# A change to a kernel

A Trainium2 kernel in raw Bass. Each change is traced through the code before it is run; then its result is given, and at the end why.

## The inputs

From the reference program:

~~~python
D_MODEL = 1024
BATCH = 1
SEQ = 256
DEPTH = 2
EPS = 1e-6
M_HEADS = 4
M_DH = D_MODEL // 8
M_W = M_HEADS * M_DH
M_CHUNK = 128
CONV_K = 4
B_HEADS = 8
B_DH = D_MODEL // 16
B_W = B_HEADS * B_DH
MOBA_BLOCK = 256
MOBA_TOPK = 3
MOBA_QCHUNK = 64
C_HEADS = 8
C_DH = D_MODEL // 16
C_VDH = 2 * C_DH
C_W = C_HEADS * C_VDH
C_QBLOCK = 128
PEER_HEADS = 8
PEER_NKEYS = 128
PEER_N = PEER_NKEYS * PEER_NKEYS
PEER_DK = 256
PEER_TOPK = 16
PEER_TOK_CHUNK = 128
IN_EVEN = 4 * M_W + 2 * M_HEADS + 3 * B_W
MIX_EVEN = M_W + B_W
IN_ODD = 4 * C_HEADS * C_DH + C_HEADS * C_VDH
N_EVEN = (DEPTH + 1) // 2
N_ODD = DEPTH // 2
DEPTH_2 = 1
HEAD_DIM = 64
MEM_LEN = 256
GRID_W = 64
NA_HEADS = D_MODEL // (2 * HEAD_DIM)
NA_WIN_ROWS = 8
NA_WIN_COLS = 16
DIL_PAIRS = ((128, 1), (512, 4), (2048, 16))
DIL_GROUPS = len(DIL_PAIRS)
DIL_HEADS_PER_GROUP = D_MODEL // (4 * HEAD_DIM)
DIL_HEADS = DIL_GROUPS * DIL_HEADS_PER_GROUP
DIL_BLOCK = 128
MEM_HEADS = 4
T5_BUCKETS = 32
T5_MAX_DIST = 1024
def setup_inputs(seed=0):
    out = dict(first_inputs(seed))
    for name, value in second_inputs(seed + 1).items():
        if name != "x":
            out[name + "_2"] = value
    return out
def setup_inputs(seed=0):
    import zlib
    import numpy as np
    out = dict(_drawn_inputs(seed))
    spreads = {}
    factors = {'norm_mix_g': 2.987,
     'ev_igate_b': 8.0,
     'ev_mnorm_g': 2.896,
     'ev_qn_g': 3.937,
     'ev_kn_g': 5.23,
     'od_qn_g': 4.071,
     'od_kn_g': 3.066,
     'g_mix_2': 2.908,
     'qk_gain_2': 3.791,
     't5_table_2': 3.173,
     'g_mem_2': 8.0,
     'b_r1_2': 50.44,
     'b_r2_2': 27.112,
     'od_onorm_g': 3.363,
     'na_rpb_2': 5.596,
     'g_ffn_2': 8.0}
    for name, (base, spread) in spreads.items():
        noise = np.random.default_rng([zlib.crc32(name.encode()), seed]).standard_normal(out[name].shape)
        drawn = base * np.exp(spread * noise) if base else spread * noise
        out[name] = jnp.asarray(drawn.astype(out[name].dtype))
    for name, factor in factors.items():
        out[name] = (out[name] * factor).astype(out[name].dtype)
    return out
~~~

## The kernel

This version passes the check below. Parts that the changes do not touch are left out, as marked.

~~~python
import math
from contextlib import ExitStack
import numpy as np
import concourse.bass as bass
from concourse import mybir
F32 = mybir.dt.float32
U32 = mybir.dt.uint32
ALU = mybir.AluOpType
ACT = mybir.ActivationFunctionType
AX = mybir.AxisListType
P = 128
D = 1024
S = 256
T = S // P
KT = D // P
EPS = 1e-6
NEG = -1e30
RING = 4
CH = 512
M_HEADS, M_DH = 4, 128
B_HEADS, C_HEADS, NA_HEADS, MEM_HEADS = 8, 8, 8, 4
DIL_GROUPS, DIL_HPG = 3, 4
DIL_PAIRS = ((128, 1), (512, 4), (2048, 16))
GRID_W, NA_KR, NA_KC = 64, 15, 31
T5_BUCKETS, T5_MAX_DIST = 32, 1024
LAM_INIT = 0.8 - 0.6 * math.exp(-0.3)
PEER_H, NKEYS, TOPK = 8, 128, 16
PEER_N = NKEYS * NKEYS
SLOTS = PEER_H * TOPK
# ... lines 30 to 40 left out
QUADS = N_EXP // QUAD
# ... lines 42 to 44 left out
C_ID, C_DIST, C_MASKT, C_NAM, C_BLK, C_IOTA = 0, 128, 512, 768, 832, 960
# ... lines 46 to 53 left out
G_EVQ, G_EVK, G_ODQ, G_ODK, G_NAQ, G_NAK, G_DLQ, G_DLK, G_MMQ, G_MMK = range(10)
# ... lines 55 to 67 left out
    first = np.clip(qc - 8, 0, GRID_W - 16)
# ... lines 69 to 126 left out
    for c0, z in ((0, 0), (512, 4), (1536, 8), (2048, 12), (2560, 16)):
# ... lines 128 to 143 left out
    units, segs = [], []
# ... lines 145 to 148 left out
        units.append(dict(chunk=chunk, base=base, n=len(parts), first=len(segs)))
        for i, (qt, kt, b, bias, val) in enumerate(parts):
# ... lines 151 to 161 left out
    flat_y, flat_h, work, spare, stat, zero = v["flat_y"], v["flat_h"], v["work"], v["spare"], v["stat"], v["zero"]
    segs = []
    def seg(u, qt, kt, h, bias, val, home, free, low, first=True, last=True):
        b = 64 * (h % 2)
        segs.append(dict(u=u, base=64 * (u % 2), q=zt(qt + h // 2)[b:b + 64, :], k=zt(kt + h // 2)[b:b + 64, :], bias=bias, v=val,
                         home=home, free=free, low=low, first=first, last=last))
    for h in range(NA_HEADS):
        bias = [na_bias[:, h, (2 - 2 * t) * GRID_W:(2 - 2 * t) * GRID_W + S] for t in range(T)]
# ... lines 170 to 185 left out
def program(nc, a, out):
    ctx = ExitStack()
    with ctx:
        ctx.enter_context(nc.allow_non_contiguous_dma(reason="small parameter columns"))
        def sb(name, shape, dt=F32):
            return ctx.enter_context(nc.sbuf_tensor(name, shape, dt))
        def sem(name):
            return ctx.enter_context(nc.semaphore(name))
# ... lines 194 to 198 left out
        hT = sb("hT", [P, KT, S])
        mod = sb("mod", [P, 5 * D])
        arena = sb("arena", [P, 32768])
        ring = arena[:, 0:RING * KT * CH].rearrange("p (r n) -> p r n", r=RING)
        zbuf = arena[:, 16384:24576]
        tk = arena[:, 24576:30720]
        work = arena[:, 30720:32768]
# ... lines 206 to 215 left out
        small = sb("small", [P, 64])
        nmax = sb("nmax", [P, 8])
        den = sb("den", [P, 8])
# ... lines 219 to 225 left out
        ident = cst[:, C_ID:C_ID + P]
# ... lines 227 to 261 left out
        gp = ctx.enter_context(nc.psum_tensor("gp", [P, 2, 512], F32))
        sp_ = ctx.enter_context(nc.psum_tensor("scores", [P, 2, 512], F32))
        tp = ctx.enter_context(nc.psum_tensor("turned", [P, 2, 512], F32))
# ... lines 265 to 271 left out
        w_landed = [sem(f"w_landed{i}") for i in range(RING)]
        d_inv = sem("d_inv")
        gemm_done = sem("gemm_done")
        gemm_moved = sem("gemm_moved")
# ... lines 276 to 280 left out
        turn_done = sem("turn_done")
        turn_moved = sem("turn_moved")
# ... lines 283 to 287 left out
        qk_done = sem("qk_done")
        s_done = sem("s_done")
        s_read = sem("s_read")
        m_done = sem("m_done")
        e_done = sem("e_done")
        t_done = sem("t_done")
        t_moved = sem("t_moved")
        o_done = sem("o_done")
        o_read = sem("o_read")
# ... lines 297 to 312 left out
        mm_arg = sem("ml_arg")
# ... lines 314 to 316 left out
        mm_read = sem("ml_read")
        em_ready = sem("em_ready")
        sig_done = sem("sig_done")
        ml_normed = sem("ml_normed")
        hn_sq = sem("hn_sq")
        hn_rt = sem("hn_rt")
        keys_in = sem("keys_in")
        scale_ready = sem("scale_ready")
# ... lines 325 to 368 left out
        lam_in = sem("lam_in")
# ... lines 370 to 405 left out
        phase_slots = {}
        for n, (name, _, _) in enumerate(slots):
            phase_slots.setdefault(name, []).append(n)
        mix_slots = phase_slots["mix"]
        vec_slots = sorted(phase_slots["vec"] + mix_slots)
        turns_of = dict(ada=(2, 0, 3, 1), vec=(2, 3), lead=(0, 1), last=(2, 3, 1, 0))
        place, before, use, taken, held = [], [], [], {}, [0] * RING
# ... lines 413 to 432 left out
        group_of = {grp: g for g, grp in enumerate(order)}
# ... lines 434 to 437 left out
        def group_end(n):
            return group_of[n, len(slots[n][2]) - 1] + 1
        def blocks_weighed(i):
            return i + 1 - sum(k < i for k in MIX_VECS)
        def slot_free(engine, n):
            if n in mix_slots:
                engine.wait_ge(gemm_done, group_of[n, 0] + 1)
            elif n in vec_slots:
                engine.wait_ge(acc_done, blocks_weighed(vec_slots.index(n)))
            else:
                engine.wait_ge(gemm_done, group_end(n))
# ... lines 449 to 461 left out
        stat = tk[:, 5888:6144]
        zero = tk[:, 5632:5632 + S]
# ... lines 464 to 471 stand in the diff
        den_last = stat[:, 64:96]
# ... lines 473 to 484 stand in the diff
            i = u if u < NA_HEADS else u + 2 * DIL_HPG
            return last_segs[i]["home"][:, t * S:(t + 1) * S]
        def last_low(u, t):
            if NA_HEADS <= u < NA_HEADS + DIL_HPG:
                c = 48 + 2 * (u - NA_HEADS) + t
                return stat[:, c:c + 1]
# ... lines 491 to 503 stand in the diff
            return op[:, 1, :] if stage_name == "moba" else (sp_[:, 0, :], sp_[:, 1, :], op[:, 0, :])[b]
        def norm_scale(b):
            return (work[:, 1024:1536], work[:, 1536:2048], work[:, 0:512])[b]
        qk_base, qk_bank, n = {}, {}, 0
        for s_name in ("moba", "block2"):
            qk_base[s_name] = n
            qk_bank[s_name] = n // 4
            n += len(QK[s_name])
        sub = tk[:, 0:2048].rearrange("p (u c n) -> p u c n", u=PEER_H, c=2)
# ... lines 513 to 521 left out
        keys = picks[:, 1024:1280].rearrange("p (c n) -> p c n", c=2)
# ... lines 523 to 536 left out
        for u, first in ((4, 9), (5, 25), (6, 61), (7, 77)):
# ... lines 538 to 546 left out
        mo_sig = tk[:, 1536:2560].rearrange("p (t n) -> p t n", t=T)
        mnorm = tk[:, 2560:3072]
# ... lines 549 to 572 left out
        earlier = gvec[:, P:2 * P]
# ... lines 574 to 689 left out
        def _(pool):
            own = [0]
            def link(ins):
                own[0] += 1
                ins.then_inc(pool_own, 1)
                pool.wait_ge(pool_own, own[0])
            def load_gain(n, src):
                if n >= 1:
# ... lines 698 to 714 stand in the diff
                    u = sg["u"]
                    pool.wait_ge(d_inv, U0 + u + 1)
                    rows = sg["home"].rearrange("p (t n) -> p t n", t=T)
                    inv = den_last[:, 2 * u:2 * u + 2].unsqueeze(2).to_broadcast([P, T, S])
                    pool.tensor_tensor(rows, rows, inv, ALU.mult).then_inc(scale_ready, 1)
# ... lines 720 to 737 left out
            pool.wait_ge(bias_w, 64)
            pool.dma_start(mnorm, bass.AP(tensor=a["ev_mnorm_g"].tensor, offset=0, ap=[[0, P], [1, 512]])).then_inc(lam_in, 16)
# ... lines 740 to 746 stand in the diff
            pool.dma_start(rbias[:, 4:36], bass.AP(tensor=a["b_r2_2"].tensor, offset=0, ap=[[0, P], [1, 32]])).then_inc(r_in, 16)
            for n in range(PICKS):
# ... lines 749 to 777 left out
        def _(pe):
            def project(name, part=slice(None), tile=None):
# ... lines 780 to 844 left out
            turned = [0]
            def turn(src, halves=2):
                for t in range(T):
                    turn_rows(src[:, t, :], halves)
            def turn_rows(rows, halves=2):
                for b in range(halves):
                    n = turned[0]
                    if n >= 2:
                        pe.wait_ge(turn_moved, n - 1)
                    for c in range(4):
                        k = 4 * b + c
                        mm = pe.transpose(tp[:, n % 2, c * P:(c + 1) * P], rows[:, k * P:(k + 1) * P], ident)
                    mm.then_inc(turn_done, 1)
                    turned[0] += 1
# ... lines 859 to 876 left out
            def hT_ready():
                pe.wait_ge(turn_moved, turned[0])
# ... lines 879 to 883 left out
            def head_spread(stage_name, i):
                b, j = divmod(i, 4)
                if j == 0:
                    pe.wait_ge(qk_inv, qk_bank[stage_name] + b + 1)
                if i >= 2:
                    pe.wait_ge(qk_done, qk_base[stage_name] + i - 1)
                for half in range(2):
                    r = 32 * j + 16 * half
                    mm = pe.matmul(tp[64 * half:64 * (half + 1), i % 2, :], ident[:, r:r + 1].to_broadcast([P, 64]),
                                   norm_scale(b), start=True, stop=True)
                mm.then_inc(qk_spread, 1)
# ... lines 895 to 905 left out
            def last_scores(p):
                n0 = qk_base["block2"]
# ... lines 908 to 931 left out
            def last_values(p):
                for i in (2 * p, 2 * p + 1):
# ... lines 934 to 938 left out
                    for c in range(T):
                        rows, c0 = sg["v"]
# ... lines 941 to 970 left out
            def last_attention():
# ... lines 972 to 983 left out
                last_scores(11)
                for p in range(6, 12):
# ... lines 986 to 1037 stand in the diff
                    project("mix", slice(k, k + 1), tile=j)
            def gates():
                for k in range(KT):
                    for part in range(2):
                        mm = pe.matmul(sp_[32 * part:32 * part + 4, part, 0:S], gate_w[:, k, 4 * part:4 * part + 4], hT[:, k, :],
# ... lines 1043 to 1052 left out
            def mlstm():
                pe.wait_ge(silu_done, 8)
                pe.wait_ge(gates_c, 1)
                def scores(hh):
                    if hh >= 2:
                        pe.wait_ge(mm_p, hh - 1)
                        pe.wait_ge(mm_arg, hh - 1)
                    q, k = zt(hh), zt(4 + hh)
                    pe.matmul(tp[:, hh % 2, 0:S], ident[0:4, hh:hh + 1].to_broadcast([4, P]), NM_,
                              start=True, stop=True).then_inc(mm_b, 1)
                    pe.matmul(sp_[:, hh % 2, 0:S], k[:, 0:P], q, start=True, stop=True)
                    pe.matmul(sp_[:, hh % 2, S:S + P], k[:, P:S], q[:, P:S], start=True, stop=True).then_inc(mm_s, 1)
                mix(0)
                scores(0)
# ... lines 1067 to 1073 stand in the diff
                    if hh >= 2:
                        pe.wait_ge(mm_read, hh - 1)
                    pt = ml_p[:, hh % 2, :]
                    o = op[:, hh % 2, :]
                    for rhs, c0, w in ((None, 0, P), (ones1, S, 1)):
                        for t in range(T):
                            for u in range(t + 1):
                                r = ones1[:, 0:1] if rhs is not None else zn[:, u, P * hh:P * (hh + 1)]
# ... lines 1082 to 1088 stand in the diff
                else:
                    pe.wait_ge(loaded, 16 * (NLOADS + 1))
                for c in range(2):
                    mm = pe.transpose(sp_[:, 1, c * P:(c + 1) * P], keys[:, c, :], ident)
# ... lines 1093 to 1314 left out
            for m in range(7):
# ... lines 1316 to 1325 left out
                project("vec", slice(*VEC_PARTS[m]))
            for i in range(len(QK["moba"])):
# ... lines 1328 to 1343 stand in the diff
            hT_ready()
            turn_keys(0)
            for m in range(RING):
                project("wq0", slice(m, m + 1))
                if m == 0:
                    project("vec", slice(14, 16))
                pe.wait_ge(gemm_moved, group_of[phase_slots["wq0"][m], 0] + 1)
# ... lines 1351 to 1362 left out
            pe.wait_ge(o_read, 12)
# ... lines 1364 to 1406 left out
            def first(p):
# ... lines 1408 to 1513 left out
        def _(act):
            own = [0]
            def link(ins):
                own[0] += 1
                ins.then_inc(act_own, 1)
                act.wait_ge(act_own, own[0])
            def move(name, part=slice(None), tile=None):
                for n in phase_slots[name][part]:
                    for i, grp in enumerate(slots[n][2]):
# ... lines 1523 to 1527 left out
                        if grp[0] == "part":
                            dst = (mix_part if name == "mix" else ada_part)[grp[1] % 2]
                        elif grp[0] == "quarters":
                            dst = mod[:, grp[1] * CH:(grp[1] + 1) * CH]
                        elif grp[0] == "sum":
                            _, l, m = grp
                            dst = mod[:, m * CH:(m + 1) * CH] if m < 10 else g2[:, l, (m - 10) * CH:(m - 9) * CH]
                        elif grp[0] in ("row", "fold"):
                            r = 32 * (grp[2] % 4)
                            dst, bank = ada_rows[r:r + 1, grp[2] // 4, :], bank[r:r + 1, :]
                        elif grp[0] == "cols":
                            dst = zt2(grp[2])
                        elif grp[0] == "tile0":
                            dst = zbuf[:, grp[2] * S:(grp[2] + 4) * S].rearrange("p (c n) -> p c n", c=4)[:, :, 0:P]
                            bank = bank.rearrange("p (c n) -> p c n", c=4)
                        elif grp[0] == "tile1":
                            dst = chunks(grp[3], grp[2])[:, :, P:S]
                            bank = bank[:, 0:grp[2] * P].rearrange("p (c n) -> p c n", c=grp[2])
                        elif grp[0] == "rows1":
                            dst, bank = zn[:, 1, grp[2]:grp[2] + S], bank[:, 0:S]
                        else:
                            buf, c0 = grp[2]
                            dst = (zn if buf == "zn" else y)[:, grp[1], c0:c0 + CH]
                        act.activation(dst, bank, ACT.Copy).then_inc(gemm_moved, 1)
            turned = [0]
            def move_turned(halves=2):
                for t in range(T):
                    move_turned_rows(t, halves)
            def move_turned_rows(t, halves=2):
                for b in range(halves):
                    n = turned[0]
                    act.wait_ge(turn_done, n + 1)
                    act.activation(hT[:, 4 * b:4 * b + 4, t * P:(t + 1) * P],
                                   tp[:, n % 2, :].rearrange("p (c n) -> p c n", c=4), ACT.Copy).then_inc(turn_moved, 1)
                    turned[0] += 1
# ... lines 1563 to 1565 left out
            def head_square(stage_name, i):
                n0 = qk_base[stage_name]
# ... lines 1568 to 1595 left out
            def last_exp(u):
                if NA_HEADS <= u < NA_HEADS + DIL_HPG:
                    act.wait_ge(m_done, U0 + u - NA_HEADS + 1)
                else:
                    act.wait_ge(s_read, B0 + (u if u < NA_HEADS else u + 2 * DIL_HPG) + 1)
                for t in range(T):
                    lp = last_logits(u, t)
                    k = 2 * u + t
                    ins = act.activation(lp, lp, ACT.Exp, scale=-1.0, bias=last_low(u, t), accum_out=den_last[:, k:k + 1])
                ins.then_inc(e_done, 1)
            def last_moved(p):
                for i in (2 * p, 2 * p + 1):
                    act.wait_ge(t_done, B0 + i + 1)
                    if i >= 4:
                        act.wait_ge(o_done, B0 + i - 3)
                    act.activation(turned_last[i % 4], tp[:, i % 2, :], ACT.Copy).then_inc(t_moved, 1)
            def last_attention():
# ... lines 1613 to 1616 left out
                for p, units in ((4, (10,)), (5, (11,)), (6, (12, 13)), (7, (14, 15))):
                    last_moved(p)
                    for u in units:
# ... lines 1620 to 1653 stand in the diff
                    ins = act.activation(dst, sp_[32 * part:32 * part + 4, part, 0:S], ACT.Identity,
                                         bias=cst[32 * part:32 * part + 4, C_GATEB + c:C_GATEB + c + 1])
                ins.then_inc(gates_f, 1)
            def gates_rest():
                act.wait_ge(gates_e, 1)
                link(act.activation(E_, A_, ACT.Exp, scale=-1.0))
                act.activation(E_, E_, ACT.Ln, bias=ones1[0:4, 0:1]).then_inc(gates_l, 1)
            def gates_out():
                act.wait_ge(gates_e, 2)
                act.activation(EM_, EM_, ACT.Exp, scale=-1.0).then_inc(em_ready, 1)
            def move_gates():
                act.wait_ge(gates_t, 1)
                act.activation(small[:, 0:16], tp[:, 0, 0:16], ACT.Copy).then_inc(gates_c, 1)
            def silu(c):
                act.wait_ge(conv_done, c + 1)
                act.activation(zt(c), work[:, (c % CONVS) * S:(c % CONVS + 1) * S], ACT.Silu).then_inc(silu_done, 1)
            def mix(i):
                if i < len(MIX_ORDER):
                    k, j = MIX_ORDER[i]
                    move("mix", slice(k, k + 1), tile=j)
            def mlstm():
                act.wait_ge(gates_c, 1)
                for hh in range(M_HEADS):
                    if hh != 1:
                        mix((0, 0, 2, 4)[hh])
                    act.wait_ge(mm_arg, hh + 1)
                    arg = ml_arg[:, hh % 2, :]
                    act.activation(arg[:, 0:S], arg[:, 0:S], ACT.Exp, bias=ml_cols[:, 0, 0, hh:hh + 1])
# ... lines 1682 to 1692 stand in the diff
            def move_scores(l, t, head):
                n = scores_of(l, t, head)
# ... lines 1695 to 1698 left out
                act.activation(sub[:, head:head + w, :, :], sp_[:, n % 2, 0:w * S].rearrange("p (u c n) -> p u c n", u=w, c=2),
                               ACT.Copy).then_inc(sub_moved, 1)
            def exp_scores(u):
                act.wait_ge(top_ready, u + 1)
                part = gate[:, col(TOPK * u):col(TOPK * u) + TOPK]
                act.activation(part, part, ACT.Exp).then_inc(gate_e, 1)
# ... lines 1705 to 1748 left out
            def move_turned_tile(t, first, shifted):
                for b in range(2):
                    act.wait_ge(d_turned, first + b + 1)
                    dst = hT[:, 4 * b:4 * b + 4, t * P:(t + 1) * P]
# ... lines 1753 to 1799 left out
            def second_layer(t):
                base = SLOTS * (t + 1)
# ... lines 1802 to 1839 left out
            def half_square(t, b, added, n):
                act.wait_ge(added, n)
                act.activation(h[:, t, b * CH:(b + 1) * CH], x[:, t, b * CH:(b + 1) * CH], ACT.Square,
                               accum_out=small[:, 46 + b:47 + b]).then_inc(sumsq, 1)
# ... lines 1844 to 1888 left out
                    for c in range(4 * m - 4, 4 * m):
                        silu(c)
# ... lines 1891 to 1897 stand in the diff
            move("vec", slice(12, 14))
            move_turned_rows(0)
            act.wait_ge(lam_s, 1)
            act.activation(small[:, 42:44], small[:, 40:42], ACT.Exp).then_inc(lam_e, 1)
# ... lines 1902 to 1975 left out
            last = QUADS - 1
# ... lines 1977 to 1987 left out
        def _(v):
            own = [0]
            def link(ins):
                own[0] += 1
                ins.then_inc(dve, 1)
                v.wait_ge(dve, own[0])
            def input_norm():
# ... lines 1995 to 2005 left out
                for half in range(2):
                    c = slice(half * CH, (half + 1) * CH)
                    v.wait_ge(gemm_moved, group_end(phase_slots["ada"][half]))
# ... lines 2009 to 2012 left out
                for half in range(2):
                    c = slice(half * CH, (half + 1) * CH)
                    v.wait_ge(gemm_moved, group_end(phase_slots["ada"][2 + half]))
# ... lines 2016 to 2019 left out
            def modrow(i):
                return mod[:, i * D:(i + 1) * D]
# ... lines 2022 to 2032 stand in the diff
                v.scalar_tensor_tensor(out=zt2(c), in0=zt2(c), scalar=gains[:, g:g + 1], in1=tp[:, i % 2, :],
                                       op0=ALU.mult, op1=ALU.mult).then_inc(qk_done, 1)
            def last_bias(p):
                for i in (2 * p, 2 * p + 1):
                    sg = last_segs[i]
                    v.wait_ge(s_done, B0 + i + 1)
                    if sg["free"]:
                        v.wait_ge(t_done, B0 + sg["free"])
# ... lines 2041 to 2043 left out
                    ins.then_inc(s_read, 1)
            def last_min(pair):
                v.wait_ge(s_read, B0 + 14 + 6 * pair)
                for h in (2 * pair, 2 * pair + 1):
                    parts = stat[:, 16 + 6 * h:22 + 6 * h].rearrange("p (t g) -> p t g", t=T)
                    v.tensor_reduce(stat[:, 48 + 2 * h:50 + 2 * h], parts, AX.X, ALU.min).then_inc(m_done, 1)
            def last_inverse(*units):
                for u in units:
                    v.wait_ge(e_done, U0 + u + 1)
                    v.reciprocal(den_last[:, 2 * u:2 * u + 2], den_last[:, 2 * u:2 * u + 2]).then_inc(d_inv, 1)
# ... lines 2054 to 2056 left out
            def last_attention():
# ... lines 2058 to 2098 left out
                last_inverse(12, 13, 14, 15)
                last_out(5, 9)
# ... lines 2101 to 2147 stand in the diff
                w = ring[:, place[n], :].rearrange("p (k c) -> p k c", k=KT)
                acc = weighed_w[i]
                if 4 <= i < 12:
                    v.wait_ge(gemm_done, group_end(vec_slots[i - 4]))
                v.wait_ge(w_landed[place[n]], 16 * (use[n] + 1))
                link(v.tensor_scalar(acc, w[:, 0, :], cact[:, 0:1], None, ALU.mult))
                link(v.scalar_tensor_tensor(out=acc[0:24, :], in0=ada_b[:, :], scalar=ident[0:24, 12 * l + m:12 * l + m + 1],
# ... lines 2155 to 2203 left out
            def mlstm():
# ... lines 2205 to 2212 left out
                def weights(hh):
                    arg = ml_arg[:, hh % 2, :]
                    pt = ml_p[:, hh % 2, :]
# ... lines 2216 to 2221 left out
                def divide(hh):
# ... lines 2223 to 2232 left out
                    v.sem_inc(mm_read, 1)
# ... lines 2234 to 2236 left out
                head_inverse("moba", 0)
# ... lines 2238 to 2240 left out
                weights(2)
                log_weights(3)
# ... lines 2243 to 2268 stand in the diff
                v.tensor_tensor(x[:, t, :], x[:, t, :], y[:, t, :], ALU.add).then_inc(x_ready, 1)
                v.wait_ge(x_ready, t + 1)
            def first_norm(t):
                v.wait_ge(d_root, t + 1)
                v.wait_ge(gvec_in, 16 * 2)
                link(v.reciprocal(small[:, 22:23], small[:, 21:22]))
# ... lines 2275 to 2292 left out
            def topk(l, t, u, stage):
                unit = PEER_H * (2 * l + t) + u
                c0 = col(TOPK * unit)
# ... lines 2296 to 2510 left out
            def memory_rows():
# ... lines 2512 to 2524 left out
                for t in range(T):
# ... lines 2526 to 2529 left out
                    v.sem_inc(h_ready, 1)
# ... lines 2531 to 2538 left out
            for g in (G_EVQ, G_ODQ, G_NAQ, G_DLQ, G_MMQ):
                link(v.tensor_scalar(gains[:, g:g + 1], gains[:, g:g + 1], 0.125, None, ALU.mult))
            input_norm()
# ... lines 2542 to 2548 stand in the diff
            first_residual(0)
            sum_of_squares(0)
# ... lines 2551 to 2553 left out
            v.sem_inc(lam_s, 1)
# ... lines 2555 to 2564 left out
            v.wait_ge(gemm_done, group_end(vec_slots[VECS - 1]))
# ... lines 2566 to 2786 left out
~~~

## The check

Each version is built for the chip and then run in the instruction-level simulator with its race detector on. The run must end, and the outputs must be finite and agree with the reference within bounds. A version can fail by a data race, a semaphore race, a deadlock, NaN or inf, wrong values, a read of memory that it has not written, or a refusal by the build. The simulator fills memory that was never written with NaN and refuses most reads of bytes that still belong to an earlier tile.

## Change 1, to the kernel above

~~~diff
--- before.py
+++ after.py
@@ -464,8 +464,8 @@
         views = dict(zt=zt, zn=zn, memv=memv, dist=dist, dil_bias=dil_bias, na_bias=na_bias, flat_y=flat_y, flat_h=flat_h, work=work,
                      spare=mod[:, 2048:5120], stat=stat, zero=zero)
         att = {"moba": attention_segments("moba", views)}
-        seg_base, unit_base = {"moba": 0}, {"moba": 0}
-        LAG = {"moba": 3}
+        causal = att["moba"][1]
+        causal_home = [work[:, CH * j:CH * (j + 1)] for j in range(4)] + [tk[:, CH * j:CH * (j + 1)] for j in range(3)] + [work[:, 0:CH]]
         last_segs, wide = last_segments(views)
         B0, U0 = len(att["moba"][1]), len(att["moba"][0])
         turned_last = [tk[:, 4608:5120], tk[:, 5120:5632], work[:, 2 * CH:3 * CH], work[:, 3 * CH:4 * CH]]
@@ -473,12 +473,9 @@
         CONVS = 6
         weighed_w = [flat_y[:, CH * (i - 18):CH * (i - 17)] if i >= 18 else flat_h[:, CH * ((i + (i >= 16) * 2) % 4):CH * ((i + (i >= 16) * 2) % 4 + 1)]
                      for i in range(VECS)]
-        logits = {"moba": [work[:, CH * i:CH * (i + 1)] for i in range(4)]}
-        turned_p = {"moba": [y[:, t, CH:2 * CH] for t in range(T)]}
-        def logit(stage_name, sg, j, t):
-            return logits[stage_name][j % 4][:, t * S:t * S + sg["keys"][t]]
-        def unit_logits(stage_name, u, t=None):
-            return logits[stage_name][units_of(stage_name)[u]["first"] % 4][:, t * S:t * S + (t + 1) * P]
+        turned_p = [y[:, t, CH:2 * CH] for t in range(T)]
+        def causal_logits(j, t):
+            return causal_home[j][:, t * S:t * S + (t + 1) * P]
         def last_logits(u, t):
             if NA_HEADS <= u < NA_HEADS + DIL_HPG:
                 return wide[u - NA_HEADS].rearrange("p (g t n) -> p t g n", t=T, n=S)[:, t]
@@ -491,13 +488,7 @@
             return last_segs[u if u < NA_HEADS else u + 2 * DIL_HPG]["low"][t]
         def last_bank(i):
             return (sp_ if i < 8 or i // 2 % 2 else gp)[:, i % 2, :]
-        def score_bank(j):
-            return (sp_, gp)[j // 2 % 2][:, j % 2, :]
-        def units_of(stage_name):
-            return att[stage_name][0]
-        def logit_slots(stage_name):
-            return 4
-        QK = {"moba": [(8, G_EVQ), (10, G_EVQ), (12, G_EVK), (14, G_EVK)],
+        QK = {"moba": [(8, G_EVQ), (12, G_EVK), (10, G_EVQ), (14, G_EVK)],
               "block2": [(0, G_NAQ), (2, G_NAQ), (4, G_NAK), (6, G_NAK), (8, G_DLQ), (10, G_DLQ), (12, G_DLQ),
                          (14, G_DLK), (16, G_DLK), (18, G_DLK), (20, G_MMQ), (22, G_MMK)]}
         def norm_bank(stage_name, b):
@@ -698,17 +689,20 @@
                     pool.wait_ge(gvec_used, T * n)
                 row = bass.AP(tensor=src.tensor, offset=src.offset, ap=[[0, P], [1, D]])
                 pool.dma_start(gvec[:], row).then_inc(gvec_in, 16)
-            def divide_rows(stage_name):
-                units, segs = att[stage_name]
-                u0 = unit_base[stage_name]
-                for i, sg in enumerate(segs):
-                    u = sg["u"]
-                    if sg["first"]:
-                        pool.wait_ge(d_inv, u0 + u + 1)
-                    inv = den[:, 2 * (u % 4):2 * (u % 4) + 2]
+            def gate_and_square():
+                pool.wait_ge(sig_done, 1)
+                pool.wait_ge(lam_in, 48)
+                pool.tensor_tensor(mo_sig, mo_sig, mnorm.unsqueeze(1).to_broadcast([P, T, CH]), ALU.mult).then_inc(sig_done, 1)
+                pool.wait_ge(mm_read, M_HEADS)
+                for t in range(T):
+                    pool.tensor_tensor(h[:, t, 0:CH], y[:, t, 0:CH], y[:, t, 0:CH], ALU.mult).then_inc(hn_sq, 1)
+            def divide_causal():
+                for j in range(len(causal)):
+                    pool.wait_ge(d_inv, j + 1)
                     for t in range(T):
-                        rows = logit(stage_name, sg, i, t)
-                        ins = pool.tensor_tensor(rows, rows, inv[:, t:t + 1].to_broadcast([P, sg["keys"][t]]), ALU.mult)
+                        rows = causal_logits(j, t)
+                        k = 2 * (j % 4) + t
+                        ins = pool.tensor_tensor(rows, rows, den[:, k:k + 1].to_broadcast([P, (t + 1) * P]), ALU.mult)
                     ins.then_inc(scale_ready, 1)
             def divide_last():
                 for sg in last_segs:
@@ -740,7 +734,8 @@
             pool.dma_start(lam_rows[:], bass.AP(tensor=a["od_lam"].tensor, offset=0, ap=[[0, P], [64, 4], [1, 64]])).then_inc(lam_in, 16)
             pool.dma_start(onorm, bass.AP(tensor=a["od_onorm_g"].tensor, offset=0, ap=[[0, P], [1, P]])).then_inc(lam_in, 16)
             load_gain(1, a["norm_ffn_g"][0])
-            divide_rows("moba")
+            gate_and_square()
+            divide_causal()
             pool.wait_ge(y_ready, 1)
             pool.dma_start(keys, a["peer_keys"][0].rearrange("c n d -> n c d")).then_inc(keys_in, 16)
             pool.dma_start(rbias[:, 0:4], bass.AP(tensor=a["b_r1_2"].tensor, offset=0, ap=[[0, P], [1, 4]])).then_inc(r_in, 16)
@@ -986,52 +981,77 @@
                     last_turn(p)
                     last_values(p - 1)
                 last_values(11)
-            def attention(stage_name):
-                units, segs = att[stage_name]
-                b0 = seg_base[stage_name]
-                u0 = unit_base[stage_name]
-                lag = LAG[stage_name]
-                def scores(j):
-                    sg = segs[j]
-                    if j >= 4:
-                        pe.wait_ge(s_read, b0 + j - 3)
+            def causal_scores(p):
+                pe.wait_ge(qk_done, 2 if p < 2 else 4)
+                for j in (2 * p, 2 * p + 1):
+                    sg = causal[j]
+                    if j >= 2:
+                        pe.wait_ge(s_read, j - 1)
                     for t in range(T):
-                        mm = pe.matmul(score_bank(j)[:, t * S:t * S + sg["keys"][t]], sg["q"][:, t * P:(t + 1) * P],
-                                       sg["k"][:, 0:sg["keys"][t]], start=True, stop=True)
+                        mm = pe.matmul(sp_[:, j % 2, t * S:t * S + (t + 1) * P], sg["q"][:, t * P:(t + 1) * P], sg["k"][:, 0:(t + 1) * P],
+                                       start=True, stop=True)
                     mm.then_inc(s_done, 1)
-                def turn_weights(i):
-                    sg = segs[i]
-                    pe.wait_ge(scale_ready, b0 + i + 1)
-                    if i >= 2:
-                        pe.wait_ge(t_moved, b0 + i - 1)
+            def causal_turn(p):
+                for j in (2 * p, 2 * p + 1):
+                    pe.wait_ge(scale_ready, j + 1)
+                    if j >= 2:
+                        pe.wait_ge(t_moved, j - 1)
+                    else:
+                        pe.wait_ge(qk_done, 4)
                     for c in range(T):
-                        for t in range(T):
-                            if c * P < sg["keys"][t]:
-                                mm = pe.transpose(tp[:, i % 2, c * S + t * P:c * S + (t + 1) * P],
-                                                  logit(stage_name, sg, i, t)[:, c * P:(c + 1) * P], ident)
+                        for t in range(c, T):
+                            mm = pe.transpose(tp[:, j % 2, c * S + t * P:c * S + (t + 1) * P],
+                                              causal_logits(j, t)[:, c * P:(c + 1) * P], ident)
                     mm.then_inc(t_done, 1)
-                def sum_values(i):
-                    sg = segs[i]
-                    un = units[sg["u"]]
-                    pe.wait_ge(t_moved, b0 + i + 1)
-                    if sg["first"] and sg["u"] >= 4:
-                        pe.wait_ge(o_read, (u0 + sg["u"]) // 2 - 1)
+            def causal_values(p):
+                for j in (2 * p, 2 * p + 1):
+                    pe.wait_ge(t_moved, j + 1)
+                    if p >= 2:
+                        pe.wait_ge(o_read, p - 1)
+                    rows, c0 = causal[j]["v"]
+                    base = 64 * (j % 2)
                     for c in range(T):
-                        q0 = 0 if c * P < sg["keys"][0] else P
-                        rows, c0 = sg["v"]
-                        mm = pe.matmul(op[un["base"]:un["base"] + 64, sg["u"] // 2 % 2, q0:S], rows[:, c, c0:c0 + 64],
-                                       turned_p[stage_name][i % 2][:, c * S + q0:(c + 1) * S],
-                                       start=sg["first"] and c == 0, stop=sg["last"] and c == T - 1, skip_group_check=True)
+                        mm = pe.matmul(op[base:base + 64, p % 2, c * P:S], rows[:, c, c0:c0 + 64], turned_p[j % 2][:, c * S + c * P:(c + 1) * S],
+                                       start=c == 0, stop=c == T - 1, skip_group_check=True)
                     mm.then_inc(o_done, 1)
-                for j in range(0, len(segs) + lag + 3, 2):
-                    for do, first in ((scores, j), (turn_weights, j - lag), (sum_values, j - lag - 2)):
-                        for i in (first, first + 1):
-                            if 0 <= i < len(segs):
-                                do(i)
-                    if stage_name == "moba" and j - lag == len(segs) - 1:
-                        pe.wait_ge(ml_normed, 1)
-                        pe.wait_ge(t_moved, b0 + len(segs))
-                        turn(y, 1)
+            def turn_memory_out(t):
+                pe.wait_ge(ml_normed, t + 1)
+                pe.wait_ge(t_moved, 3 + 3 * t)
+                turn_rows(y[:, t, :], 1)
+            def out0_tile0(m, k0, k1):
+                n = phase_slots["out0"][m]
+                g = group_of[n, 0]
+                w = ring[:, place[n], :].rearrange("p (k c) -> p k c", k=KT)
+                if k0 == 0:
+                    pe.wait_ge(w_landed[place[n]], 16 * (use[n] + 1))
+                    pe.wait_ge(gemm_moved, g - 1)
+                for k in range(k0, k1):
+                    mm = pe.matmul(gp[:, g % 2, :], hT[:, k, 0:P], w[:, k, :], start=k == 0, stop=k == KT - 1)
+                if k1 == KT:
+                    mm.then_inc(gemm_done, 1)
+            def causal_attention():
+                causal_scores(0)
+                mix(6)
+                head_spread("moba", 2)
+                head_spread("moba", 3)
+                causal_scores(1)
+                mix(7)
+                causal_turn(0)
+                causal_scores(2)
+                causal_values(0)
+                causal_turn(1)
+                turn_memory_out(0)
+                causal_scores(3)
+                causal_values(1)
+                hT_ready()
+                out0_tile0(0, 0, 4)
+                causal_turn(2)
+                out0_tile0(1, 0, 4)
+                causal_values(2)
+                turn_memory_out(1)
+                pe.wait_ge(turn_moved, turned[0] - 1)
+                causal_turn(3)
+                causal_values(3)
             def mix(i):
                 if i < len(MIX_ORDER):
                     k, j = MIX_ORDER[i]
@@ -1067,7 +1087,11 @@
                 for hh in range(M_HEADS):
                     if hh + 1 < M_HEADS:
                         scores(hh + 1)
-                    mix(2 * hh + 1)
+                        mix(2 * hh + 1)
+                    else:
+                        pe.wait_ge(mm_arg, M_HEADS)
+                        head_spread("moba", 0)
+                        head_spread("moba", 1)
                     pe.wait_ge(mm_p, hh + 1)
                     if hh == 1:
                         pe.wait_ge(qk_root, 1)
@@ -1082,7 +1106,8 @@
                                 mm = pe.matmul(o[:, c0 + t * w:c0 + (t + 1) * w], pt[:, (t + u) * P:(t + u + 1) * P], r,
                                                start=u == 0, stop=u == t)
                     mm.then_inc(mm_o, 1)
-                    mix(2 * hh + 2)
+                    if hh < 2:
+                        mix(2 * hh + 2)
             def turn_keys(l):
                 if l == 0:
                     pe.wait_ge(keys_in, 16)
@@ -1328,16 +1353,12 @@
                 head_sum("moba", i)
             project("vec", slice(10, 12))
             mlstm()
-            pe.wait_ge(mm_arg, M_HEADS)
-            for i in range(len(QK["moba"])):
-                head_spread("moba", i)
-            pe.wait_ge(qk_done, len(QK["moba"]))
-            pe.wait_ge(gemm_moved, group_end(mix_slots[-1]))
-            attention("moba")
+            causal_attention()
             hT_ready()
             pe.wait_ge(o_read, 4)
-            for t in range(T):
-                project("out0", tile=t)
+            out0_tile0(0, 4, 8)
+            out0_tile0(1, 4, 8)
+            project("out0", tile=1)
             project("vec", slice(12, 14))
             pe.wait_ge(h_ready, T + 1)
             turn_rows(h[:, 0, :])
@@ -1620,34 +1641,37 @@
                         last_exp(u)
                 for p in range(8, 12):
                     last_moved(p)
-            def attention(stage_name):
-                units, segs = att[stage_name]
-                b0 = seg_base[stage_name]
-                u0 = unit_base[stage_name]
-                lag = LAG[stage_name]
-                for j in range(len(segs) + lag):
-                    i = j - lag
-                    if 0 <= i < len(segs):
-                        q0 = 0 if segs[i]["keys"][0] == S else P
-                        act.wait_ge(t_done, b0 + i + 1)
-                        if i >= 2:
-                            act.wait_ge(o_done, b0 + i - 1)
-                        pt = turned_p[stage_name][i % 2]
-                        if q0:
-                            act.activation(pt[:, 0:S], tp[:, i % 2, 0:S], ACT.Copy)
-                            act.activation(pt[:, S + P:2 * S], tp[:, i % 2, S + P:2 * S], ACT.Copy).then_inc(t_moved, 1)
-                        else:
-                            act.activation(pt, tp[:, i % 2, :], ACT.Copy).then_inc(t_moved, 1)
-                    if j < len(segs) and segs[j]["last"]:
-                        u = segs[j]["u"]
-                        act.wait_ge(m_done, u0 + u + 1)
-                        for t in range(T):
-                            lp = unit_logits(stage_name, u, t)
-                            k = 2 * (u % 4) + t
-                            ins = act.activation(lp, lp, ACT.Exp, bias=nmax[:, k:k + 1], accum_out=den[:, k:k + 1])
-                        ins.then_inc(e_done, 1)
-                if stage_name == "moba":
-                    move_turned(1)
+            def causal_exp(*units):
+                for u in units:
+                    act.wait_ge(m_done, u + 1)
+                    for t in range(T):
+                        lp = causal_logits(u, t)
+                        k = 2 * (u % 4) + t
+                        ins = act.activation(lp, lp, ACT.Exp, bias=nmax[:, k:k + 1], accum_out=den[:, k:k + 1])
+                    ins.then_inc(e_done, 1)
+            def causal_moved(p):
+                for j in (2 * p, 2 * p + 1):
+                    act.wait_ge(t_done, j + 1)
+                    if j >= 2:
+                        act.wait_ge(o_done, j - 1)
+                    pt = turned_p[j % 2]
+                    act.activation(pt[:, 0:S], tp[:, j % 2, 0:S], ACT.Copy)
+                    act.activation(pt[:, S + P:2 * S], tp[:, j % 2, S + P:2 * S], ACT.Copy).then_inc(t_moved, 1)
+            def causal_attention():
+                causal_exp(0, 1)
+                mix(6)
+                act.wait_ge(hn_sq, 3)
+                act.activation(small[:, 32:40], small[:, 24:32], ACT.Sqrt).then_inc(hn_rt, 1)
+                mix(7)
+                causal_moved(0)
+                causal_exp(2, 3)
+                causal_moved(1)
+                causal_exp(4, 5)
+                move_turned_rows(0, 1)
+                causal_moved(2)
+                causal_exp(6, 7)
+                move_turned_rows(1, 1)
+                causal_moved(3)
             def gates_in():
                 act.wait_ge(gates_mm, 1)
                 for part, (dst, c) in enumerate(((I_, 0), (F_, 1))):
@@ -1682,11 +1706,7 @@
                     act.activation(arg[:, S:S + P], arg[:, S:S + P], ACT.Exp, bias=ml_cols[:, 0, 1, hh:hh + 1]).then_inc(mm_exp, 1)
                     if hh:
                         mix((0, 1, 3, 5)[hh])
-                mix(6)
-                mix(7)
                 act.activation(mo_sig, zn[:, :, 512:1024], ACT.Sigmoid).then_inc(sig_done, 1)
-                act.wait_ge(hn_sq, 1)
-                act.activation(small[:, 32:40], small[:, 24:32], ACT.Sqrt).then_inc(hn_rt, 1)
             def move_keys(l):
                 act.wait_ge(keys_t, l + 1)
                 act.activation(keysT, sp_[:, 1, 0:S].rearrange("p (c n) -> p c n", c=2), ACT.Copy).then_inc(keys_m, 1)
@@ -1891,7 +1911,7 @@
             head_norms("moba")
             move("vec", slice(10, 12))
             mlstm()
-            attention("moba")
+            causal_attention()
             move("out0", tile=0)
             tile_root(0)
             move("out0", tile=1)
@@ -2022,11 +2042,6 @@
             def head_inverse(stage_name, b):
                 v.wait_ge(qk_root, qk_bank[stage_name] + b + 1)
                 v.reciprocal(norm_scale(b), norm_scale(b)).then_inc(qk_inv, 1)
-            def head_scales(stage_name):
-                q = QK[stage_name]
-                n0 = qk_base[stage_name]
-                for i in range(len(q)):
-                    head_scale(stage_name, i)
             def head_scale(stage_name, i):
                 c, g = QK[stage_name][i]
                 v.wait_ge(qk_spread, qk_base[stage_name] + i + 1)
@@ -2101,47 +2116,50 @@
                 last_out(6, 10)
                 last_out(7, 11)
                 v.wait_ge(o_read, U0 // 2 + 8)
-            def attention(stage_name):
-                units, segs = att[stage_name]
-                b0 = seg_base[stage_name]
-                u0 = unit_base[stage_name]
-                lag = LAG[stage_name]
-                nslots = logit_slots(stage_name)
-                for j in range(len(segs) + lag + 2):
-                    if stage_name == "moba" and j == len(segs):
-                        mlstm_scale()
-                    if j < len(segs):
-                        sg = segs[j]
-                        v.wait_ge(s_done, b0 + j + 1)
-                        if j >= nslots:
-                            v.wait_ge(t_done, b0 + j - nslots + 1)
-                        for t in range(T):
-                            dst = logit(stage_name, sg, j, t)
-                            sc = score_bank(j)[:, t * S:t * S + sg["keys"][t]]
-                            ins = v.scalar_tensor_tensor(out=dst, in0=sg["bias"][1][t], scalar=sg["bias"][2], in1=sc,
-                                                         op0=ALU.mult, op1=ALU.add)
-                        ins.then_inc(s_read, 1)
-                        if sg["last"]:
-                            u = sg["u"]
-                            k = 2 * (u % 4)
-                            v.wait_ge(s_read, b0 + j + 1)
-                            if u >= 4:
-                                v.wait_ge(scale_ready, b0 + units[u - 4]["first"] + units[u - 4]["n"])
-                            for t in range(T):
-                                ins = v.tensor_reduce(nmax[:, k + t:k + t + 1], unit_logits(stage_name, u, t), AX.X, ALU.max, negate=True)
-                            ins.then_inc(m_done, 1)
-                    i = j - 1
-                    if 0 <= i < len(segs) and segs[i]["last"]:
-                        u = segs[i]["u"]
-                        d = den[:, 2 * (u % 4):2 * (u % 4) + 2]
-                        v.wait_ge(e_done, u0 + u + 1)
-                        v.reciprocal(d, d).then_inc(d_inv, 1)
-                    i = j - lag - 2
-                    if i >= 0 and segs[i]["last"] and segs[i]["u"] % 2 == 1:
-                        u = segs[i]["u"]
-                        v.wait_ge(o_done, b0 + i + 1)
-                        v.tensor_copy(hT[:, units[u]["chunk"], :], op[:, u // 2 % 2, 0:S]).then_inc(o_read, 1)
-                v.wait_ge(o_read, (u0 + len(units)) // 2)
+            def causal_bias(p):
+                for j in (2 * p, 2 * p + 1):
+                    bias = causal[j]["bias"]
+                    k = 2 * (j % 4)
+                    v.wait_ge(s_done, j + 1)
+                    if j == 7:
+                        v.wait_ge(t_done, 1)
+                    for t in range(T):
+                        ins = v.scalar_tensor_tensor(out=causal_logits(j, t), in0=bias[1][t], scalar=bias[2],
+                                                     in1=sp_[:, j % 2, t * S:t * S + (t + 1) * P], op0=ALU.mult, op1=ALU.add)
+                    ins.then_inc(s_read, 1)
+                    v.wait_ge(s_read, j + 1)
+                    if j >= 4:
+                        v.wait_ge(scale_ready, j - 3)
+                    for t in range(T):
+                        ins = v.tensor_reduce(nmax[:, k + t:k + t + 1], causal_logits(j, t), AX.X, ALU.max, negate=True)
+                    ins.then_inc(m_done, 1)
+            def causal_inverse(*units):
+                for u in units:
+                    d = den[:, 2 * (u % 4):2 * (u % 4) + 2]
+                    v.wait_ge(e_done, u + 1)
+                    v.reciprocal(d, d).then_inc(d_inv, 1)
+            def causal_out(p):
+                v.wait_ge(o_done, 2 * p + 2)
+                v.tensor_copy(hT[:, 4 + p, :], op[:, p % 2, 0:S]).then_inc(o_read, 1)
+            def causal_attention():
+                causal_bias(0)
+                head_scale("moba", 2)
+                head_scale("moba", 3)
+                causal_inverse(0, 1)
+                memory_squares()
+                causal_bias(1)
+                memory_scale(0)
+                causal_inverse(2, 3)
+                causal_bias(2)
+                causal_out(0)
+                memory_scale(1)
+                causal_inverse(4, 5)
+                causal_out(1)
+                causal_bias(3)
+                causal_inverse(6, 7)
+                causal_out(2)
+                causal_out(3)
+                v.wait_ge(o_read, 4)
             def weigh(i):
                 n = vec_slots[i]
                 _, l, m = slots[n][2][0]
@@ -2243,26 +2261,27 @@
                 divide(1)
                 weights(3)
                 divide(2)
+                head_scale("moba", 0)
+                head_scale("moba", 1)
                 divide(3)
-                head_scales("moba")
-                yh = y[:, :, 0:512].rearrange("p t (h n) -> p t h n", h=M_HEADS)
+            def memory_squares():
                 sq = h[:, :, 0:512].rearrange("p t (h n) -> p t h n", h=M_HEADS)
                 for t in range(T):
-                    link(v.tensor_tensor(sq[:, t], yh[:, t], yh[:, t], ALU.mult))
-                    link(v.tensor_reduce(small[:, 24 + t * M_HEADS:24 + (t + 1) * M_HEADS], sq[:, t], AX.X, ALU.add))
+                    v.wait_ge(hn_sq, t + 1)
+                    ins = v.tensor_reduce(small[:, 24 + t * M_HEADS:24 + (t + 1) * M_HEADS], sq[:, t], AX.X, ALU.add)
+                link(ins)
                 v.tensor_scalar(small[:, 24:32], small[:, 24:32], 1.0 / M_DH, EPS, ALU.mult, ALU.add).then_inc(hn_sq, 1)
-            def mlstm_scale():
-                yh = y[:, :, 0:512].rearrange("p t (h n) -> p t h n", h=M_HEADS)
-                v.wait_ge(hn_rt, 1)
-                link(v.reciprocal(small[:, 32:40], small[:, 32:40]))
-                r = small[:, 32:40].rearrange("p (t h) -> p t h", t=T)
-                v.wait_ge(sig_done, 1)
-                v.wait_ge(lam_in, 48)
-                for t in range(T):
-                    link(v.tensor_tensor(yh[:, t], yh[:, t], r[:, t, :].unsqueeze(2).to_broadcast([P, M_HEADS, M_DH]), ALU.mult))
-                    link(v.tensor_tensor(y[:, t, 0:512], y[:, t, 0:512], mnorm, ALU.mult))
-                    link(v.tensor_tensor(y[:, t, 0:512], y[:, t, 0:512], mo_sig[:, t, :], ALU.mult))
-                v.sem_inc(ml_normed, 1)
+            def memory_scale(t):
+                if t == 0:
+                    v.wait_ge(hn_rt, 1)
+                    link(v.reciprocal(small[:, 32:40], small[:, 32:40]))
+                    v.wait_ge(sig_done, 2)
+                for hh in range(M_HEADS):
+                    rows = y[:, t, P * hh:P * (hh + 1)]
+                    k = 32 + M_HEADS * t + hh
+                    ins = v.scalar_tensor_tensor(out=rows, in0=rows, scalar=small[:, k:k + 1], in1=mo_sig[:, t, P * hh:P * (hh + 1)],
+                                                 op0=ALU.mult, op1=ALU.mult)
+                ins.then_inc(ml_normed, 1)
             def first_residual(t):
                 v.wait_ge(gemm_moved, group_of[phase_slots["out0"][-1], t] + 1)
                 link(v.tensor_tensor(y[:, t, :], y[:, t, :], modrow(2), ALU.mult))
@@ -2542,7 +2561,7 @@
             weigh_and_gate()
             v.wait_ge(gemm_moved, last_group["in0"])
             mlstm()
-            attention("moba")
+            causal_attention()
             v.sem_inc(y_ready, 1)
             for i in range(16, 18):
                 weigh(i)
~~~

### Trace

1. Hunks in order.
- Setup: `causal`, `causal_home` (work slots 0-3, tk slots 0-2, work slot 0), `turned_p`, `causal_logits`; `score_bank` goes; `QK["moba"]` is reordered to 8, 12, 10, 14.
- Pool: `gate_and_square` (`mo_sig`, `mnorm`, `h`, `hn_sq`, `sig_done`) and `divide_causal`.
- PE: `causal_*`, `turn_memory_out`, `out0_tile0`; `mlstm` drops mix(6) to mix(8) and takes spreads 0 and 1; the main line changes.
- ACT: `causal_exp`, `causal_moved`, `causal_attention`; mix(6), mix(7) and the sqrt move.
- DVE: `causal_bias`, `causal_inverse`, `causal_out`, `memory_squares`, `memory_scale`; `mlstm` takes scales 0 and 1.

2. Homes. `work` is tk-adjacent arena columns 30720:32768, four slots of 512. `norm_scale(0)` is `work[:, 1024:1536]`, which is slot 2. Spreads read it as the moving operand. Does logit 2 overwrite it early? `causal_bias(1)` writes slot 2 after `head_scale("moba", 3)`, which waits `qk_spread` 4, so spreads 2 and 3 have finished. Closed by `v.wait_ge(qk_spread, qk_base[stage_name] + i + 1)`. Slots 0 and 1 are written in `causal_bias(0)`; conv scratch there was consumed by silu, and `pe.wait_ge(silu_done, 8)` precedes mlstm matmuls that precede DVE's scales.

3. tk slots 0-2 are tk 0:1536. `mo_sig` is tk 1536:2560 and `mnorm` tk 2560:3072, so slots end exactly where `mo_sig` begins. What else lives in tk 0:1536 (`sub`, perhaps `ml_arg`, `ml_p`) is partly left out. `sub` is written later by `move_scores`. `keys` is `picks[:, 1024:1280]`, placement unseen; its DMA follows `y_ready`, as before. If `ml_arg` or `ml_p` were there, slots 4-6 are written from `causal_bias(2)`, after `s_done` 5, later on PE's in-order queue than all mlstm matmuls. ACT's exps there were complete through `mm_exp`. No clash shows.

4. Scores. Units go two to a chunk: head 0 uses q tile 8, k tile 12; heads 0-3 use tiles 8, 9 and 12, 13. Each QK entry covers a pair (`zt2(c)`, 512 columns), so entries 0 and 1 cover heads 0-3, matching `pe.wait_ge(qk_done, 2 if p < 2 else 4)`. `head_scale` increments `qk_done` in index order. The gains move with their tiles. Do the norm rows move too? `head_square`, `head_sum` take i from `QK[stage_name]` and row `32*j` follows i, so the same index governs both.

5. `head_spread` 0 writes tp bank 0. mlstm `scores(hh)` wrote `tp[:, hh % 2]`, read under `mm_arg`. `pe.wait_ge(mm_arg, M_HEADS)` precedes the spreads. Spread 2 waits qk_done 1, spread 3 waits 2. In DVE order, head_scale 0 and 1 follow `divide(2)`. `divide(2)` needs `mm_o` 3. On PE at hh=3, spreads 0, 1 come after hh=2's `mm_o`. DVE then scales, then `divide(3)`, which needs PE hh=3: `mm_p` 4 from `weights(3)`, earlier on DVE, and `mm_read` 2 from `divide(1)`. No cycle.

6. `causal_scores(0)` writes sp_ banks 0 and 1. mlstm's scores of hh=2,3 were in sp_; who read them? `weights` reads before `mm_p`; PE waited `mm_p` 4 before hh=3's values. Closed. j=0 and 1 use separate banks; j=2 waits `s_read` 1. Both PE writes and DVE reads are ordered.

7. mix. The order on PE is mix(0); 1,2 at hh=0; 3,4 at hh=1; 5 at hh=2; then 6, 7. ACT: hh=0 gives `(0,0,2,4)[0]` = 0; hh=1 only 1; hh=2 gives 2 and 3; hh=3 gives 4 and 5; then 6 after `causal_exp(0, 1)` and 7. PE's mix uses gp, with two banks; mix(n) waits for gemm_moved of n-2. PE's mix(6) needs move 4, at ACT hh=3 before its exp waits `mm_arg` 4, fine. ACT's causal_exp(0,1) needs m_done 2, from causal_bias(0), needing s_done 2 issued before mix(6). Mix(7) needs move 5. No cycle.
   What does mix feed? `MIX_ORDER` and `mix_part` are in left-out lines; formerly the PE waited `gemm_moved >= group_end(mix_slots[-1])` before attention, so mix results feed something attention reads. Names show `zn` values and `mo_sig`'s input `zn[:, :, 512:1024]`? `move("mix")` with grp "part" goes to `mix_part`, as adaLN partials; slots are freed as vec slots, and `MIX_VECS` removes them from weighing. So mix looks like modulation for vec, or other kinds.

8. Are causal values from zn written before? `rows, c0 = causal[j]["v"]` names a left-out buffer. The in0 wait `v.wait_ge(gemm_moved, last_group["in0"])` precedes DVE's mlstm, so in0 outputs are settled before any PE wait on DVE's mlstm or causal work is met. Closed for in0.

9. Sqrt handshake. `hn_sq` now counts 2 Pool squares and 1 DVE: 3. DVE waits t+1. Pool's two squares post in order; each waits `mm_read` 4. `v.sem_inc(mm_read, 1)` comes after `divide` lines left out; are y writes complete? The printed `sem_inc` follows a presumably linked write. ACT waits 3 before the sqrt; DVE's third inc follows `link(ins)`. The two reduces write different columns; link waits on the second's completion only, which in-order DVE implies the first. Pool's square inc t=0 then t=1 on the same engine. The Trainium skill's GPSIMD page says the eight cores do not synchronise between consecutive instructions, but an instruction's semaphore fires when all cores are done, and core order is FIFO, so counts order.
   The square reads y columns 0:512 and writes h 0:512. h is also `flat_h`, whose weighing scratch `weighed_w` i<18 uses; squares were placed in h before by DVE, ordered by DVE's own waits. Now Pool writes. Pool's wait `mm_read` 4 comes from DVE after all earlier weighs. Later DVE h writes (weigh 16-17) follow memory_squares. Closed.

10. `sig_done`: ACT increments to 1 at the end of mlstm, Pool to 2; Pool's waits on 1, and DVE waits 2. Single increments in a chain. `lam_in` 48 is three DMAs, all issued earlier on Pool; the previous code waited on 48 too. Does Pool stall before `gate_and_square`? `load_gain(1, ...)` precedes; it waits `gvec_used >= T`, as it did before `divide_rows`. That is an already-passing order.
   ACT's sigmoid reads zn 512:1024 and writes `mo_sig` (tk 1536:2560) at the end of mlstm, as before.

11. Deadlock run. Pool: gate, squares, then divides 0.. Pool waits `mm_read` 4, DVE's divide(3). DVE then causal_bias(0), head_scale 2, 3 (needs spreads 2, 3; PE behind mix(6), satisfied by step 7). `causal_inverse(0, 1)` needs e_done 2. memory_squares needs Pool hn_sq 2, which precedes divides. causal_bias(1) needs s_done 4: PE's causal_scores(1) needs s_read 2, qk_done 2. memory_scale(0): needs hn_rt, ACT after mix(6) needing hn_sq 3. ACT's mix(6) needs PE's mix(6). Fine. inverse(2,3): ACT after mix(7), `causal_moved(0)`, needing t_done 2, scale_ready 2 (d_inv 2 done), qk_done 4 done. Exps 2,3. Next causal_bias(2) needs s_done 6: PE causal_scores(2) after causal_turn(0), s_read 4; yes. u=4 needs scale_ready 1. causal_out(0): o_done 2 needs t_moved 2. memory_scale(1), inverse(4,5): ACT `causal_moved(1)` needs t_done 4 (d_inv 4 done) and o_done 2. PE then turn_memory_out(0): ml_normed needs the increments of memory_scale(0), reached.

12. `ml_normed`: incremented 1 per t, waits t+1. For tile 0, `turn_rows(y[:, 0, :], 1)` uses tp bank `n % 2`, waits `turn_moved n-1` and `t_moved 3+3t`. What is n's parity? For t=0, tp bank must be free of causal j=2 (bank 0, freed at t_moved 3) if n is even; bank 1 would need t_moved 4. For t=1, t_moved 6 covers j=5 (bank 1) and j=4. So parity even, then odd, is assumed. Prior `turned[0]`: whole turns move `halves=2` per t, so counts come in twos; it is even before. n even: t=0 uses bank 0, t=1 bank 1. Consistent.
   Next, causal_turn(2) j=4 writes bank 0: `hT_ready()` waits turn_moved first. j=5 writes bank 1 under t_moved 4. causal_turn(3): j=6 bank 0 under t_moved 5; j=7 bank 1 after `turn_rows` tile 1: must wait its move, bank 1, which is turn_moved = `turned[0]`. The code has `pe.wait_ge(turn_moved, turned[0] - 1)`, one short: it is already met by tile 0's move. j=7 then waits `t_moved` 6, which precedes the move of tile 1.

13. Does another wait close it? j=7 also waits `scale_ready` 8. scale_ready 8 needs d_inv 8, from e_done 8 of `causal_exp(6, 7)`, which on ACT comes before `move_turned_rows(1, 1)`. So that does not order the move. Correction needed on whether the count is one short: with `turned[0]` incremented after emission, after tile 1's turn `turned[0]` = n1+1, and its completed move makes turn_moved n1+1. The wait asks n1, tile 0's move only. ACT waits turn_done n1+1 and then reads `tp[:, n % 2]`.

14. If bank parity were the reverse (n odd for t=0): t=0 would use bank 1 at t_moved 3 while j=3's move may still be reading bank 1, and t=1 would use bank 0 with j=6 racing tile 1's move. Either way the collision stands.15. Remaining places, briefly. `out0_tile0(0, 0, 4)` and `(1, 0, 4)` read hT chunks 0-3, tile 0, after `hT_ready()`; `causal_out` writes chunks 4-7, and the second halves follow `o_read` 4. Two open groups sit in different gp banks g%2 and (g+1)%2, if the groups are adjacent (order lines left out). In `causal_values`, op bank p%2 waits `o_read p-1`; for p<2, `divide(3)` precedes DVE's causal work, and the wait through `scale_ready` covers it. Logit 7 reuses slot 0 under `t_done` 1. `den` and `nmax` reuse closes with `scale_ready, j-3`.

16. Weighing. The waits elsewhere keep every order tested, and no cycle was found. The one open pair is ACT's read in `move_turned_rows(1, 1)` of tp bank 1 against the PE transpose of j=7 into tp bank 1. `scale_ready` 8 flows from an ACT instruction issued before that read, so timing usually puts the read first, yet nothing orders the two. The PSUM page warns that a TensorE write and a ScalarE read of one bank collide. A race detector that looks for missing order should report this. The parity of `turned[0]` rests partly on left-out lines, but both parities leave a conflict. Forecast: a data race at `pe.wait_ge(turn_moved, turned[0] - 1)`.

Verdict before the run: it fails with a data race (chance of passing: 24 in 100).

### Result

The version failed with a data race.

~~~text
PsumBankConflict: PSUM bank conflict (core 0): Activation READ(turned) and the earlier PE WRITE(turned) both use PSUM bank 5, partitions 0-31, and nothing orders them: the earlier instruction is PE instruction #424 and engine Activation is only synchronized with PE instructions through #418.
Prior Instruction I-3317 :  PE Matmult out=[dt.float32@turned_set+896:[[1024, 128], [1, 128]]] in=[dt.float32@cst_set:[[1501, 128], [1, 128]], dt.float32@arena_set+31104:[[32768, 128], [1, 128]]] start_tensor_calc=True stop_tensor_calc=True is_transpose=True tile_size=(128, 128) tile_position=(0, 0)  update:S[t_done]++1
Current Instruction I-8634 : ACT Activation wait:S[turn_done]>=6 out=[dt.float32@hT_set+128:[[2048, 128], [256, 4], [1, 128]]] in=[dt.float32@turned_set+512:[[1024, 128], [1, 512]], 0, 1, 0] func=ActivationFunctionType.Copy  update:S[turn_moved]++1
~~~

## Trying a fix

Step 12 found this. `turn_done>=6` makes tile 1's turn n = 5, so step 12's even parity holds. The write at `turned_set+896`, from arena 31104 (`work` slot 0), is j = 7's last transpose. `turned[0] - 1` asks 5; the repair must ask 6.

~~~diff
--- before.py
+++ after.py
@@ -1050,5 +1050,5 @@
                 causal_values(2)
                 turn_memory_out(1)
-                pe.wait_ge(turn_moved, turned[0] - 1)
+                pe.wait_ge(turn_moved, turned[0])
                 causal_turn(3)
                 causal_values(3)
~~~

The PE now waits for `turn_moved` 6, which is posted by the very read that collided, so j = 7 cannot write bank 1 before it. A deadlock is the new risk: `causal_exp(6, 7)` precedes that move, but its inputs need only `causal_scores(3)`, `causal_values(1)` and earlier PE work, and tile 1's turn is already issued. A later fault in the `out0_tile0` second halves or left-out lines could still show. Chance of passing: 86 in 100.

The patched version passed the check.

The pass confirms that this one wait let j = 7 in too early, and the patch cures that; the patched version was not run on a chip. It gives up the overlap of j = 6, whose bank was already free, with tile 1's move. The forecast speaks only of the inputs of `causal_exp(6, 7)`; in ACT's order `causal_moved(2)` comes first and needs `causal_turn(2)`, also issued before the wait.

## Why change 1 failed

The PSUM page of the Trainium skill says the hardware does not arbitrate when two engines meet in one bank and quadrant: it raises an error, and a read that collides mostly returns wrong data. Before the change, `turn(y, 1)` followed all causal transposes and waited for their moves. A chip is exposed if a late `w_landed` in `out0_tile0(1, 0, 4)` holds the PE while the divides finish (not run).

The trace in hindsight. The forecast was right. Step 12 decided it with "one short: it is already met by tile 0's move"; step 13 checked that `scale_ready` 8 gives no order.

One claim in step 16 has no support: "timing usually puts the read first". In the run that failed, the message lists the PE write as the earlier access. The even count in step 12 rested partly on left-out lines; the message settles it, so step 14's reverse case does not arise.

In step 7, "mix(n) waits for gemm_moved of n-2" rests on left-out lines, as does "`divide(2)` needs `mm_o` 3" in step 5. Step 7's "so mix results feed something attention reads" does not follow: the removed `score_bank` put half of the old scores in `gp`, the buffer that step 7 gives to mix, so the old wait may be there merely to free those banks. Its "slots are freed as vec slots" is false: `slot_free` tests `n in mix_slots` first and frees them on `gemm_done`.

The patched version keeps everything else of the change, so under the check no other ordering doubt stands there.

To carry over. When a change interleaves a second user into a ring of PSUM banks, recount for each reuse which increment marks the previous reader of that same bank as done, and check that the new write is ordered after it, by a wait or by another path. Here the wait one short was met by the other bank's move.
